# Semaphore accounting for the down-projection weight loads of the MoE phase, across the sync and activation streams

A Trainium2 kernel in raw Bass, reviewed for correctness before it was run.

## The reference

~~~python
import math
import jax, jax.numpy as jnp
from jax import lax
import numpy as np
D_MODEL = 1024
BATCH = 1
SEQ = 512
DEPTH = 2
DEC_BATCH = 1
DEC_SEQ = 32
PAST_LEN = 256
CHUNK = 64
Q_BLOCK = 128
HEAD_DIM = 64
N_DIFF_HEADS = D_MODEL // 256
N_SB_HEADS = D_MODEL // 128
N_FOX_HEADS = D_MODEL // HEAD_DIM
DIFF_W = N_DIFF_HEADS * 2 * HEAD_DIM
SB_W = N_SB_HEADS * HEAD_DIM
FOX_W = N_FOX_HEADS * HEAD_DIM
ROPE_DIM = HEAD_DIM // 4
ROPE_THETA = 500000.0
N_EXPERTS = 16
N_GROUPS = 4
EXPERTS_PER_GROUP = N_EXPERTS // N_GROUPS
TOP_K = 2
D_EXPERT = D_MODEL // 2
N_EVEN = (DEPTH + 1) // 2
N_ODD = DEPTH // 2
FORGET_BIAS_INIT = 3.0
EPS = 1e-6
kernel_name = 'hybrid_stream_diff_sb_fox_moe_step'
def _rmsnorm(x, g):
    xf = x.astype(jnp.float32)
    y = xf * lax.rsqrt(jnp.mean(xf * xf, axis=-1, keepdims=True) + EPS)
    return y.astype(x.dtype) * g
def _rope(x, pos):
    half = ROPE_DIM // 2
    inv = ROPE_THETA ** (-jnp.arange(half, dtype=jnp.float32) / half)
    ang = pos.astype(jnp.float32)[:, None] * inv[None, :]
    cos = jnp.cos(ang)[:, None, None, :]
    sin = jnp.sin(ang)[:, None, None, :]
    xr = x[..., :ROPE_DIM].astype(jnp.float32)
    x1, x2 = xr[..., :half], xr[..., half:]
    rot = jnp.concatenate([x1 * cos - x2 * sin, x2 * cos + x1 * sin], axis=-1)
    return jnp.concatenate([rot.astype(x.dtype), x[..., ROPE_DIM:]], axis=-1)
def _sweep(fn, q_arrays, q_pos):
    T = q_pos.shape[0]
    if T <= Q_BLOCK:
        return fn(*q_arrays, q_pos)
    nb = T // Q_BLOCK
    def split(a):
        return jnp.moveaxis(a.reshape(a.shape[0], nb, Q_BLOCK, *a.shape[2:]), 1, 0)
    xs = (*[split(a) for a in q_arrays], q_pos.reshape(nb, Q_BLOCK))
    out = lax.map(lambda args: fn(*args), xs)
    out = jnp.moveaxis(out, 0, 1)
    return out.reshape(out.shape[0], T, *out.shape[3:])
def _diff_block(q, qpos, k, v, kpos, lam):
    s = jnp.einsum('bqhcd,bkhcd->bchqk', q, k).astype(jnp.float32) * (HEAD_DIM ** -0.5)
    vis = (kpos[None, :] // CHUNK) <= (qpos[:, None] // CHUNK)
    p = jax.nn.softmax(jnp.where(vis, s, -jnp.inf), axis=-1)
    w = p[:, 0] - lam * p[:, 1]
    return jnp.einsum('bhqk,bkhe->bqhe', w.astype(v.dtype), v)
def _sb_block(q, qpos, k, v, kpos):
    z = jnp.einsum('bqhd,bkhd->bhqk', q, k).astype(jnp.float32) * (HEAD_DIM ** -0.5)
    vis = kpos[None, :] < qpos[:, None]
    log_keep = jnp.where(vis, jax.nn.log_sigmoid(-z), 0.0)
    later = lax.cumsum(log_keep, axis=3, reverse=True) - log_keep
    w = jnp.where(vis, jnp.exp(jax.nn.log_sigmoid(z) + later), 0.0)
    return jnp.einsum('bhqk,bkhd->bqhd', w.astype(v.dtype), v)
def _fox_block(q, dq, qpos, k, v, dk, kpos):
    s = jnp.einsum('bqhd,bkhd->bhqk', q, k).astype(jnp.float32) * (HEAD_DIM ** -0.5)
    bias = jnp.moveaxis(dq, 1, 2)[..., :, None] - jnp.moveaxis(dk, 1, 2)[..., None, :]
    vis = kpos[None, :] <= qpos[:, None]
    p = jax.nn.softmax(jnp.where(vis, s + bias, -jnp.inf), axis=-1)
    return jnp.einsum('bhqk,bkhd->bqhd', p.astype(v.dtype), v)
def _even_mixer(h, past, w_in, w_out, lq1, lk1, lq2, lk2, subln_g, layer):
    B, T, _ = h.shape
    P = 0 if past is None else past[0].shape[1]
    qpos = P + jnp.arange(T)
    kpos = jnp.arange(P + T)
    proj = h @ w_in
    aq, ak, av, bq, bk, bv = jnp.split(
        proj, [DIFF_W, 2 * DIFF_W, 3 * DIFF_W, 3 * DIFF_W + SB_W, 3 * DIFF_W + 2 * SB_W], axis=-1)
    aq = _rope(aq.reshape(B, T, N_DIFF_HEADS, 2, HEAD_DIM), qpos)
    ak = _rope(ak.reshape(B, T, N_DIFF_HEADS, 2, HEAD_DIM), qpos).reshape(B, T, N_DIFF_HEADS, 2 * HEAD_DIM)
    av = av.reshape(B, T, N_DIFF_HEADS, 2 * HEAD_DIM)
    bq = bq.reshape(B, T, N_SB_HEADS, HEAD_DIM)
    bk = bk.reshape(B, T, N_SB_HEADS, HEAD_DIM)
    bv = bv.reshape(B, T, N_SB_HEADS, HEAD_DIM)
    rows = (ak, av, bk, bv)
    if past is None:
        ak_all, av_all, bk_all, bv_all = ak, av, bk, bv
    else:
        ak_all = jnp.concatenate([past[0], ak], axis=1)
        av_all = jnp.concatenate([past[1], av], axis=1)
        bk_all = jnp.concatenate([past[2], bk], axis=1)
        bv_all = jnp.concatenate([past[3], bv], axis=1)
    lam_init = 0.8 - 0.6 * math.exp(-0.3 * layer)
    f32 = jnp.float32
    lam = (jnp.exp(jnp.sum(lq1.astype(f32) * lk1.astype(f32)))
           - jnp.exp(jnp.sum(lq2.astype(f32) * lk2.astype(f32))) + lam_init)
    kd = ak_all.reshape(B, P + T, N_DIFF_HEADS, 2, HEAD_DIM)
    a_out = _sweep(lambda qb, pb: _diff_block(qb, pb, kd, av_all, kpos, lam), (aq,), qpos)
    a_out = _rmsnorm(a_out, subln_g) * (1.0 - lam_init)
    b_out = _sweep(lambda qb, pb: _sb_block(qb, pb, bk_all, bv_all, kpos), (bq,), qpos)
    mixed = jnp.concatenate([a_out.reshape(B, T, DIFF_W), b_out.reshape(B, T, SB_W)], axis=-1)
    return mixed @ w_out, rows
def _odd_mixer(h, past, w_in, b_f, w_out):
    B, T, _ = h.shape
    P = 0 if past is None else past[0].shape[1]
    qpos = P + jnp.arange(T)
    kpos = jnp.arange(P + T)
    proj = h @ w_in
    q, k, v, fl = jnp.split(proj, [FOX_W, 2 * FOX_W, 3 * FOX_W], axis=-1)
    q = q.reshape(B, T, N_FOX_HEADS, HEAD_DIM)
    k = k.reshape(B, T, N_FOX_HEADS, HEAD_DIM)
    v = v.reshape(B, T, N_FOX_HEADS, HEAD_DIM)
    logf = jax.nn.log_sigmoid((fl + b_f).astype(jnp.float32))
    rows = (k, v, logf)
    if past is None:
        k_all, v_all, logf_all = k, v, logf
    else:
        k_all = jnp.concatenate([past[0], k], axis=1)
        v_all = jnp.concatenate([past[1], v], axis=1)
        logf_all = jnp.concatenate([past[2].astype(jnp.float32), logf], axis=1)
    dcum = jnp.cumsum(logf_all, axis=1)
    dq = dcum[:, P:]
    o = _sweep(lambda qb, db, pb: _fox_block(qb, db, pb, k_all, v_all, dcum, kpos), (q, dq), qpos)
    return o.reshape(B, T, FOX_W) @ w_out, rows
def _moe(h, w_router, b_router, w_gate, w_up, w_down):
    B, T, D = h.shape
    t = h.reshape(B * T, D)
    s = jax.nn.sigmoid((t @ w_router).astype(jnp.float32))
    sel = s + b_router.astype(jnp.float32)
    grp_score = lax.top_k(sel.reshape(-1, N_GROUPS, EXPERTS_PER_GROUP), TOP_K)[0].sum(-1)
    grp = jnp.argmax(grp_score, axis=-1)
    in_grp = (jnp.arange(N_EXPERTS) // EXPERTS_PER_GROUP)[None, :] == grp[:, None]
    _, idx = lax.top_k(jnp.where(in_grp, sel, -jnp.inf), TOP_K)
    w = jnp.take_along_axis(s, idx, axis=-1)
    w = w / jnp.sum(w, axis=-1, keepdims=True)
    gates = jnp.sum(jax.nn.one_hot(idx, N_EXPERTS, dtype=jnp.float32) * w[..., None], axis=1)
    a = jax.nn.silu(jnp.einsum('nd,edf->nef', t, w_gate)) * jnp.einsum('nd,edf->nef', t, w_up)
    a = a * gates[:, :, None].astype(a.dtype)
    return jnp.einsum('nef,efd->nd', a, w_down).reshape(B, T, D)
def _trunk(x, c, past, wts):
    new_even, new_odd = [], []
    for l in range(DEPTH):
        mod = jax.nn.silu(c) @ wts['w_ada'][l] + wts['b_ada'][l]
        sh1, sc1, g1, sh2, sc2, g2 = [m[:, None, :] for m in jnp.split(mod, 6, axis=-1)]
        h = _rmsnorm(x, wts['norm_mix'][l]) * (1.0 + sc1) + sh1
        i = l // 2
        if l % 2 == 0:
            p = None if past is None else (past['diff_k'][i], past['diff_v'][i], past['sb_k'][i], past['sb_v'][i])
            out, rows = _even_mixer(h, p, wts['w_in_even'][i], wts['w_out_even'][i], wts['diff_lq1'][i],
                                    wts['diff_lk1'][i], wts['diff_lq2'][i], wts['diff_lk2'][i],
                                    wts['diff_subln'][i], l)
            new_even.append(rows)
        else:
            p = None if past is None else (past['fox_k'][i], past['fox_v'][i], past['fox_logf'][i])
            out, rows = _odd_mixer(h, p, wts['w_in_odd'][i], wts['b_forget'][i], wts['w_out_odd'][i])
            new_odd.append(rows)
        x = x + g1 * out
        h = _rmsnorm(x, wts['norm_ffn'][l]) * (1.0 + sc2) + sh2
        x = x + g2 * _moe(h, wts['w_router'], wts['b_router'], wts['w_gate'][l], wts['w_up'][l], wts['w_down'][l])
    y = _rmsnorm(x, wts['norm_final'])
    even = [jnp.stack(r, axis=0) for r in zip(*new_even)]
    odd = [jnp.stack(r, axis=0) for r in zip(*new_odd)]
    return y, even, odd
def setup_inputs(seed: int = 0) -> dict:
    key = jax.random.key(seed)
    ks = iter(jax.random.split(key, 40))
    def nrm(shape, scale=1.0):
        return jax.random.normal(next(ks), shape, jnp.float32) * scale
    D = D_MODEL
    return {
        'x_prompt': nrm((BATCH, SEQ, D)),
        'x_sample': nrm((DEC_BATCH, DEC_SEQ, D)),
        'c_prompt': nrm((BATCH, D)),
        'c_sample': nrm((DEC_BATCH, D)),
        'cache_diff_k': nrm((N_EVEN, DEC_BATCH, PAST_LEN, N_DIFF_HEADS, 2 * HEAD_DIM)),
        'cache_diff_v': nrm((N_EVEN, DEC_BATCH, PAST_LEN, N_DIFF_HEADS, 2 * HEAD_DIM)),
        'cache_sb_k': nrm((N_EVEN, DEC_BATCH, PAST_LEN, N_SB_HEADS, HEAD_DIM)),
        'cache_sb_v': nrm((N_EVEN, DEC_BATCH, PAST_LEN, N_SB_HEADS, HEAD_DIM)),
        'cache_fox_k': nrm((N_ODD, DEC_BATCH, PAST_LEN, N_FOX_HEADS, HEAD_DIM)),
        'cache_fox_v': nrm((N_ODD, DEC_BATCH, PAST_LEN, N_FOX_HEADS, HEAD_DIM)),
        'cache_fox_logf': jax.nn.log_sigmoid(FORGET_BIAS_INIT + nrm((N_ODD, DEC_BATCH, PAST_LEN, N_FOX_HEADS))),
        'w_ada': nrm((DEPTH, D, 6 * D), 0.5 * D ** -0.5),
        'b_ada': nrm((DEPTH, 6 * D), 0.02),
        'norm_mix': 1.0 + nrm((DEPTH, D), 0.02),
        'norm_ffn': 1.0 + nrm((DEPTH, D), 0.02),
        'w_in_even': nrm((N_EVEN, D, 3 * DIFF_W + 3 * SB_W), D ** -0.5),
        'w_out_even': nrm((N_EVEN, DIFF_W + SB_W, D), (DIFF_W + SB_W) ** -0.5),
        'diff_lq1': nrm((N_EVEN, HEAD_DIM), 0.1),
        'diff_lk1': nrm((N_EVEN, HEAD_DIM), 0.1),
        'diff_lq2': nrm((N_EVEN, HEAD_DIM), 0.1),
        'diff_lk2': nrm((N_EVEN, HEAD_DIM), 0.1),
        'diff_subln': 1.0 + nrm((N_EVEN, 2 * HEAD_DIM), 0.02),
        'w_in_odd': nrm((N_ODD, D, 3 * FOX_W + N_FOX_HEADS), D ** -0.5),
        'b_forget': FORGET_BIAS_INIT + nrm((N_ODD, N_FOX_HEADS), 0.1),
        'w_out_odd': nrm((N_ODD, FOX_W, D), FOX_W ** -0.5),
        'w_router': nrm((D, N_EXPERTS), D ** -0.5),
        'b_router': nrm((N_EXPERTS,), 0.01),
        'w_gate': nrm((DEPTH, N_EXPERTS, D, D_EXPERT), D ** -0.5),
        'w_up': nrm((DEPTH, N_EXPERTS, D, D_EXPERT), D ** -0.5),
        'w_down': nrm((DEPTH, N_EXPERTS, D_EXPERT, D), D_EXPERT ** -0.5),
        'norm_final': 1.0 + nrm((D,), 0.02),
    }
def reference(x_prompt, x_sample, c_prompt, c_sample, cache_diff_k, cache_diff_v, cache_sb_k, cache_sb_v,
              cache_fox_k, cache_fox_v, cache_fox_logf, w_ada, b_ada, norm_mix, norm_ffn, w_in_even,
              w_out_even, diff_lq1, diff_lk1, diff_lq2, diff_lk2, diff_subln, w_in_odd, b_forget, w_out_odd,
              w_router, b_router, w_gate, w_up, w_down, norm_final):
    wts = {'w_ada': w_ada, 'b_ada': b_ada, 'norm_mix': norm_mix, 'norm_ffn': norm_ffn,
           'w_in_even': w_in_even, 'w_out_even': w_out_even, 'diff_lq1': diff_lq1, 'diff_lk1': diff_lk1,
           'diff_lq2': diff_lq2, 'diff_lk2': diff_lk2, 'diff_subln': diff_subln, 'w_in_odd': w_in_odd,
           'b_forget': b_forget, 'w_out_odd': w_out_odd, 'w_router': w_router, 'b_router': b_router,
           'w_gate': w_gate, 'w_up': w_up, 'w_down': w_down, 'norm_final': norm_final}
    past = {'diff_k': cache_diff_k, 'diff_v': cache_diff_v, 'sb_k': cache_sb_k, 'sb_v': cache_sb_v,
            'fox_k': cache_fox_k, 'fox_v': cache_fox_v, 'fox_logf': cache_fox_logf}
    y_prompt, (dk_p, dv_p, sk_p, sv_p), (fk_p, fv_p, fl_p) = _trunk(x_prompt, c_prompt, None, wts)
    y_sample, (dk_s, dv_s, sk_s, sv_s), (fk_s, fv_s, fl_s) = _trunk(x_sample, c_sample, past, wts)
    return (y_prompt, y_sample, dk_p, dv_p, sk_p, sv_p, fk_p, fv_p, fl_p,
            dk_s, dv_s, sk_s, sv_s, fk_s, fv_s, fl_s)
_drawn_inputs = setup_inputs
def setup_inputs(seed=0):
    import zlib
    import numpy as np
    out = dict(_drawn_inputs(seed))
    spreads = {}
    factors = {}
    for name, (base, spread) in spreads.items():
        noise = np.random.default_rng([zlib.crc32(name.encode()), seed]).standard_normal(out[name].shape)
        drawn = base * np.exp(spread * noise) if base else spread * noise
        out[name] = __import__('jax').numpy.asarray(drawn.astype(out[name].dtype))
    for name, factor in factors.items():
        out[name] = (out[name] * factor).astype(out[name].dtype)
    return out
~~~

## The kernel before

This version failed with a semaphore race:

~~~text
SemaphoreRace: Activation (I-7822) waits for semaphore $213 mo_wd0 >= 272, which can be met by SP (I-378) (incremented it to 272) and also by SP (I-406) (incremented it to 288): on hardware the wait may pass after either.
~~~

Parts that the change does not touch are left out, as marked.

~~~python
from contextlib import ExitStack
import numpy as np
import concourse.bass as bass
from concourse import mybir
F32 = mybir.dt.float32
F32R = mybir.dt.float32r
BF16 = mybir.dt.bfloat16
I32 = mybir.dt.int32
ALU = mybir.AluOpType
ACT = mybir.ActivationFunctionType
X = mybir.AxisListType.X
P = 128
D = 1024
KD = D // P
SEQ, DEC, PAST = 512, 32, 256
NT = SEQ // P
TILES = NT + 1
TOK = SEQ + DEC
HD = 64
N_DIFF, N_SB, N_FOX = D // 256, D // 128, D // HD
QKV = 3 * D
CB = 512
NE, NG, EPG = 16, 4, 4
DE = D // 2
KE = DE // P
EPS = 1e-6
NEG = -1e30
LAM_INIT = 0.8 - 0.6
MAX_ITEMS = (2 * TOK + NE * (P - 1)) // P + 1
SLOTS = MAX_ITEMS * P
HT_LEN = KD * TOK + P - DEC
# ... lines 32 to 48 left out
def encoder_step(nc, a, out, rope_dram):
    ctx = ExitStack()
    with ctx:
        def sb(name, shape, dt=F32):
            return ctx.enter_context(nc.sbuf_tensor(name, shape, dt))
        def sems(prefix, *names):
            return {n: ctx.enter_context(nc.semaphore(f"{prefix}_{n}")) for n in names}
# ... lines 56 to 65 left out
        moe_in = nc.dram_tensor("moe_in", (TOK, D), F32, kind="Internal").ap()
        moe_out = nc.dram_tensor("moe_out", (2 * TOK, D), F32, kind="Internal").ap()
        mod_rows = nc.dram_tensor("mod_rows", (2, 2, 6 * D), F32, kind="Internal").ap()
# ... lines 69 to 118 left out
        bank = [ctx.enter_context(nc.psum_tensor(f"bank{i}", [P, 512], F32)) for i in range(8)]
        hT = hT_flat[:, 0:KD * TOK].rearrange("p (k c) -> p k c", k=KD)
        hT2_flat = work[:, 0:HT_LEN]
        hT2 = hT2_flat[:, 0:KD * TOK].rearrange("p (k c) -> p k c", k=KD)
        g = sems("g", "settled", "phase", "const", "load_x", "load_small", "load_rest", "load_rope", "pre_w", "setup")
        out_sems = sems("out", "kv0_0", "kv0_1", "kv1_0", "kv1_1", "y")
        phase_no = {"pe": 0, "act": 0, "dve": 0, "pool": 0}
        def phase_end(name, eng):
            phase_no[name] += 1
            eng.drain()
            eng.sem_inc(g["phase"], 1)
            eng.wait_ge(g["phase"], 4 * phase_no[name])
        def settle(eng):
            eng.sem_inc(g["settled"], 1)
        block = ctx.enter_context(nc.Block())
        PH = {}
# ... lines 135 to 187 left out
        def setup_dve(dve):
# ... lines 189 to 192 left out
            for i in range(2):
                lk.do(dve.tensor_tensor(lamv[:, 2 * i, :], lamv[:, 2 * i, :], lamv[:, 2 * i + 1, :], ALU.mult))
                lk.do(dve.reduce_sum(lam[:, i:i + 1], lamv[:, 2 * i, :], X))
            dve.tensor_scalar(subg[:, :], subg[:, :], 1.0 - LAM_INIT, None, ALU.mult)
            phase_end("dve", dve)
        def setup_sync(sp):
# ... lines 199 to 223 left out
        AD = sems("ada", "w0", "w1", "bias", "mv", "part", "sum", "row", "stored", "mix", "ffn", "out")
# ... lines 225 to 292 left out
        def ada_pe(pe):
            pe.sem_inc(AD["w0"], 48)
            pe.sem_inc(AD["w1"], 48)
            for c in range(4):
                if c < 2:
# ... lines 298 to 330 left out
        NORM = sems("norm", "square", "rstd", "scaled", "shifted", "tr", "ev_a", "ev_v", "self", "gain", "shift_v")
        NORM_NO = {"norm_mix0": 0, "norm_ffn0": 1, "norm_mix1": 2, "norm_ffn1": 3}
# ... lines 333 to 341 left out
        EV_A, EV_V = (0, 10, 15, 25), (0, 10, 15, 25)
        def norm_act(act, name):
# ... lines 344 to 359 left out
            phase_end("act", act)
        def row_rstd(act, o, evacuate=None):
            s = NORM
            def square(t):
# ... lines 364 to 458 left out
        RT = sems("rt", "logits", "e", "turned", "self", "mask", "pos", "cnt", "rows", "near", "far", "map", "slots", "h")
# ... lines 460 to 474 left out
        NB, BW = 8, 3 * P
        UNITS = NB * TILES
        DIFF_UNITS = N_DIFF * TILES
        SAMPLE = SEQ
        FU = sems("fu", "raw0", "raw1", "hi", "lo", "mm", "ev_a", "ev_v")
# ... lines 480 to 564 left out
        def key_tiles(i):
            return [(j, P, P * j) for j in range(i + 1)] if i < NT else [(4, P, 0), (5, P, P), (6, DEC, 2 * P)]
        F0 = sems("f0", "past0", "past1", "lam", "rope_self", "roped", "tr", "tr_ev", "o_ev")
        DF = sems("df", "s", "m", "e", "self_v", "w", "pt", "pt_ev", "pv", "sq", "ss", "self_a", "rs", "normed")
        SB = sems("sb", "z", "self_a", "e", "sp", "r", "tri", "w", "pv")
# ... lines 570 to 579 left out
        SB_R = (1, 3, 5, 5, 5)
# ... lines 581 to 1001 left out
        def even_dve(dve):
# ... lines 1003 to 1009 left out
            def diff_weights(u):
# ... lines 1011 to 1014 left out
                lk.do(dve.reciprocal(small[0:r, o + 4:o + 6], small[0:r, o + 2:o + 4]))
                dve.tensor_scalar(small[0:r, o + 5:o + 6], small[0:r, o + 5:o + 6], lam[0:r, 2:3], None, ALU.mult)
                lk.do(dve.tensor_scalar(p[0:r, 0, 0:n], p[0:r, 0, 0:n], small[0:r, o + 4:o + 5], None, ALU.mult))
                dve.scalar_tensor_tensor(out=p[0:r, 0, 0:n], in0=p[0:r, 1, 0:n], scalar=small[0:r, o + 5:o + 6],
                                         in1=p[0:r, 0, 0:n], op0=ALU.mult, op1=ALU.add).then_inc(DF["w"], 1)
# ... lines 1020 to 1125 left out
        FG = sems("fg", "pe", "act", "dve", "self_a")
        FG_PE = {"logits": 1, "past": 2, "turned": 3}
        FG_ACT = {"log": 1, "second": 2, "third": 3, "rows": 4}
        FG_DVE = {"biased": 1, "logf": 2, "second": 3, "rest": 4, "first": 5}
        FX = sems("fx", "past0", "past1", "tr", "tr_ev", "s", "m", "e", "p", "pt", "pt_ev", "pv", "o_ev", "self_v")
# ... lines 1131 to 1378 left out
        def fox_dve(dve):
# ... lines 1380 to 1386 left out
            def normed(u):
# ... lines 1388 to 1393 left out
                for h in range(2):
                    dve.tensor_scalar(fx_p[u % 2][h][0:r, 0:n], fx_p[u % 2][h][0:r, 0:n], small[0:r, c + h:c + h + 1], None,
                                      ALU.mult).then_inc(FX["p"], 1)
            def k_out(i):
# ... lines 1398 to 1411 left out
            dve.wait_ge(g["load_rest"], 64)
            dve.tensor_scalar(fg_y[:, 0:SEQ], bank[7][0:N_FOX, :], bf_t[:, :], None, ALU.add)
            lk.do(dve.tensor_scalar(fg_y[:, SEQ:TOK], bank[6][0:N_FOX, 0:DEC], bf_t[:, :], None, ALU.add))
            dve.wait_ge(FG["pe"], FG_PE["past"])
            dve.tensor_copy(fg_late[:, 0:PAST], bank[5][0:N_FOX, 0:PAST]).then_inc(FG["dve"], 1)
# ... lines 1417 to 1458 left out
        OUT = sems("outp", "w0", "w1", "hi", "lo", "mm", "ev", "add", "add_v")
        o_tmp = arena[:, 0:1024].rearrange("p (u c) -> p u c", u=2)
        out_hi = [ring[:, 2, :], arena[:, 1024:1024 + KD * CB]]
        OUT_PIECES = []
# ... lines 1463 to 1483 left out
                        if k == 0 and u >= 8:
                            pe.wait_ge(s["ev"], 10 * l + u - 7)
                        last = split_product(bank[u % 8][:, :], tile_cols(hT2_flat, k, t), tile_cols(hT_flat, k, t),
                                             hi[:, k, :], lo[:, k, :], k == 0, k == KD - 1)
                        if k == KD - 1:
                            last.then_inc(s["mm"], 1)
            phase_end("pe", pe)
        def kv_stored(eng, l):
            for n in range(2):
                eng.wait_ge(out_sems[f"kv{l}_{n}"], 16 * 2 * NB)
        def out_act(act, l):
            act.activation(r32(hT2_flat[:, KD * TOK:HT_LEN]), ones[:, 0:P - DEC], ACT.Copy)
            for n, hi, low, mix in OUT_PIECES:
                act.wait_ge(OUT[f"w{n}"], 16 * l + 16)
                if n == 1:
                    kv_stored(act, l)
                act.activation(r32(hi), mix, ACT.Copy).then_inc(OUT["hi"], 1)
            phase_end("act", act)
        def out_dve(dve, l):
            s = OUT
            for i, (n, hi, low, mix) in enumerate(OUT_PIECES):
                dve.wait_ge(s["hi"], len(OUT_PIECES) * l + i + 1)
                dve.tensor_tensor(r32(low), mix, f32(hi), ALU.subtract).then_inc(s["lo"], 1)
            kv_stored(dve, l)
            dve.wait_ge(AD["out"], 32 * (l + 1))
            for u in range(2 * TILES):
                n, t = u // TILES, u % TILES
                r = rows(t)
                dve.wait_ge(s["mm"], 10 * l + u + 1)
                if u - 2 in OUT_DVE:
                    dve.wait_ge(s["add_v"], len(OUT_DVE) * l + OUT_DVE.index(u - 2) + 1)
                if u >= 2 and u - 2 in OUT_POOL:
                    dve.wait_ge(s["add"], len(OUT_POOL) * l + OUT_POOL.index(u - 2) + 1)
                dve.tensor_tensor(o_tmp[0:r, u % 2, :], bank[u % 8][0:r, :], bc[0:r, G1, group(t), CB * n:CB * n + CB],
                                  ALU.mult).then_inc(s["ev"], 1)
                if u in OUT_DVE:
                    dve.wait_ge(s["ev"], 10 * l + u + 1)
                    out_add(dve, u).then_inc(s["add_v"], 1)
            phase_end("dve", dve)
        def out_add(eng, u):
            n, t = u // TILES, u % TILES
            r, c = rows(t), slice(CB * n, CB * n + CB)
            return eng.tensor_tensor(x[0:r, t, c], x[0:r, t, c], o_tmp[0:r, u % 2, :], ALU.add)
        OUT_DVE = (5, 7, 9)
        OUT_POOL = [u for u in range(2 * TILES) if u not in OUT_DVE]
        def out_pool(pool, l):
            for i, u in enumerate(OUT_POOL):
                pool.wait_ge(OUT["ev"], 10 * l + u + 1)
                out_add(pool, u).then_inc(OUT["add"], 1)
            phase_end("pool", pool)
        MO = sems("mo", "wg0", "wg1", "wu0", "wu1", "wd0", "wd1", "hi_g", "hi_u", "hi_d", "lo_g", "lo_u", "lo_d",
                  "lop_g", "lop_u", "lop_d", "x", "tx", "xh", "xl", "g", "sg", "u", "a", "at", "ah", "al", "d", "ev", "y", "now_tok", "now_out")
        m_x = arena[:, 0:1024]
        m_xh = arena[:, 1024:2048].rearrange("p (k c) -> p k c", k=KD)
        m_xl = arena[:, 2048:3072].rearrange("p (k c) -> p k c", k=KD)
        m_sg = arena[:, 3072:3584]
        m_a = arena[:, 3584:4096]
        m_ah = arena[:, 4096:4608].rearrange("p (k c) -> p k c", k=KE)
        m_al = arena[:, 4608:5120].rearrange("p (k c) -> p k c", k=KE)
        m_y = arena[:, 8192:9216]
        SLAB = KD * CB
        m_low = {"g": ring[:, 0, :], "u": ring[:, 1, :], "d": ring[:, 2, :]}
        m_high = {"g": hT_flat[:, 0:SLAB], "u": work[:, 0:SLAB], "d": arena[:, 10240:10240 + SLAB]}
        def slab_of(c, last_down):
            return "g" if last_down else c
        def piece(v, q):
            return v[:, SLAB // 4 * q:SLAB // 4 * (q + 1)]
        def item_no(eng, which):
            i = {"first": 0, "last": 1, "end": 2, "last-1": 3}[which]
            return eng.value_load(n_items[0:1, i:i + 1], min_val=(0, 8, 9, 7)[i], max_val=2 * MAX_ITEMS)
        def first_item(eng, l):
            return 0 if l == 0 else item_no(eng, "first")
        def layer_first(eng, l):
            return 0 if l == 0 else eng.value_load(n_items[0:1, 4:5], min_val=9, max_val=MAX_ITEMS)
        def split_high(act, c, n, *pieces, last_down=False):
            v = slab_of(c, last_down)
            for q in pieces:
                if q in (0, 2):
                    act.wait_ge(MO[f"w{c}{q // 2}"], 16 * n if c == "d" else 16 * n + 16)
                act.activation(r32(piece(m_high[v], q)), piece(m_low[v], q), ACT.Copy).then_inc(MO[f"hi_{c}"], 1)
        def split_low(dve, c, n, *pieces, last_down=False):
            v = slab_of(c, last_down)
            for q in pieces:
                dve.wait_ge(MO[f"hi_{c}"], 4 * n + q + 1)
                dve.tensor_tensor(r32(piece(m_low[v], q)), piece(m_low[v], q), f32(piece(m_high[v], q)),
                                  ALU.subtract).then_inc(MO[f"lo_{c}"], 1)
        rt_self = [0]
        rt = arena[:, 5120:9216]
        e_rows = rt[0:NE, 3200:3200 + TOK]
        rt2 = arena[:, 10240:14336]
        slot_hot = rt2[:, 0:1280].rearrange("p (n s) -> p n s", s=P)
        item_ge = rt2[:, 1280:1540].rearrange("p (n i) -> p n i", i=MAX_ITEMS + 1)
        item_hot = rt2[:, 1540:1790].rearrange("p (n i) -> p n i", i=MAX_ITEMS)
        item_val = rt2[:, 1790:2290].rearrange("p (n i) -> p n i", i=2 * MAX_ITEMS)
        row_no, item_0, slot_no = rt2[:, 2290:2300], rt2[:, 2300:2326], rt2[:, 2326:2454]
        slot_of, slot_in, items_below = rt2[:, 2454:2464], rt2[:, 2464:2474], rt2[:, 2474:2484]
        row_of, unused, second = rt2[:, 2484:2509], rt2[:, 2509:2534], rt2[:, 2534:2559]
        assert MAX_ITEMS == 25
        def rv(i, n=TILES * NE):
            return rt[:, 96 * i:96 * i + n]
        def route_pe(pe, l):
            s = RT
            pe.wait_ge(s["e"], l + 1)
            for t in range(TILES):
                last = nc.tensor.transpose(bank[0][0:rows(t), NE * t:NE * t + NE], e_rows[:, cols(t)], ident[0:NE, 0:NE])
            last.then_inc(s["turned"], 1)
            pe.wait_ge(s["mask"], l + 1)
            nc.tensor.matmul(bank[1][:, 0:TILES * NE], before_b[:, :], mask_b[:, :], start=True, stop=False, skip_group_check=True)
            for e in range(TILES):
                m = mask_b[:, NE * e:NE * e + NE].unsqueeze(1).to_broadcast([P, TILES - e, NE])
                last = nc.tensor.matmul(bank[1][:, NE * (e + 1):NE * (TILES + 1)].rearrange("p (t e) -> p t e", e=NE),
                                        ones_b[:, :], m, start=False, stop=e == TILES - 1, skip_group_check=True)
            last.then_inc(s["pos"], 1)
            for c in range(2):
                pe.wait_ge(s[("near", "far")[c]], l + 1)
                for t in range(TILES):
                    r, ct = rows(t), TILES * c + t
                    last = nc.tensor.matmul(bank[2][:, 0:2 * MAX_ITEMS], slot_hot[0:r, ct, :], item_val[0:r, ct, :],
                                            start=ct == 0, stop=ct == 2 * TILES - 1)
            last.then_inc(s["map"], 1)
            phase_end("pe", pe)
        def route_act(act, l):
            s = RT
            act.preload_act_table_set("natural_log_exp_and_others")
            act.wait_ge(s["logits"], l + 1)
            act.activation(e_rows[:, 0:SEQ], bank[6][0:NE, :], ACT.Exp, scale=-1.0)
            act.activation(e_rows[:, SEQ:TOK], bank[7][0:NE, 0:DEC], ACT.Exp, scale=-1.0).then_inc(s["e"], 1)
            first = layer_first(act, l)
            split_high(act, "g", first, 0, 1, 2, 3)
            split_high(act, "u", first, 0, 1)
            phase_end("act", act)
        def route_pool(pool, l):
# ... lines 1616 to 1634 left out
        def item_rows_in(pool, n, i):
            pool.tensor_copy(now_tok[:, :], slot_tok[:, bass.ds(i, 1)]).then_inc(MO["now_tok"], 1)
            pool.wait_ge(MO["now_tok"], n + 1)
            settle(pool)
            pool.indirect_dma_start(m_x, None, moe_in, bass.IndirectOffsetOnAxis(now_tok[:, :], 0),
                                    bounds_check=TOK - 1, oob_is_err=False).then_inc(MO["x"], 16)
        def item_rows_out(pool, n, i):
            pool.tensor_copy(now_out[:, :], slot_out[:, bass.ds(i, 1)]).then_inc(MO["now_out"], 1)
            pool.wait_ge(MO["now_out"], n + 1)
            settle(pool)
            pool.indirect_dma_start(moe_out, bass.IndirectOffsetOnAxis(now_out[:, :], 0), m_y, None,
                                    bounds_check=2 * TOK - 1, oob_is_err=False).then_inc(MO["y"], 16)
        def route_dve(dve, l):
            s = RT
# ... lines 1649 to 1659 left out
            dve.wait_ge(s["turned"], l + 1)
            lk.step(dve.tensor_scalar(sig[:, 0:NT * NE], bank[0][:, 0:NT * NE], 1.0, None, ALU.add))
            lk.do(dve.tensor_scalar(sig[0:DEC, NT * NE:TILES * NE], bank[0][0:DEC, NT * NE:TILES * NE], 1.0, None, ALU.add))
            lk.do(dve.reciprocal(sig, sig))
            lk.do(dve.tensor_tensor(T3(sel, NE), T3(sig, NE), bt(br[:, :], NE), ALU.add))
# ... lines 1665 to 1702 left out
            lk.do(dve.tensor_tensor(st, end, nt_, ALU.subtract))
            lk.do(dve.tensor_scalar(st, st, float(P), None, ALU.mult))
            lk.do(dve.tensor_copy(dst[:, 0:NT * NE], bank[1][:, 0:NT * NE]))
            lk.do(dve.memset(dst[:, NT * NE:TILES * NE], 0.0))
# ... lines 1707 to 1709 left out
                lk.do(dve.tensor_tensor(tmp, dst, oh, ALU.mult))
                lk.do(dve.tensor_reduce(slot_of[:, TILES * c:TILES * (c + 1)], T3(tmp, NE), X, ALU.add))
            n = 2 * TILES
            wide = lambda v, k: v.unsqueeze(2).to_broadcast([P, n, k])
            lk.do(dve.tensor_tensor(item_ge, wide(slot_of, MAX_ITEMS + 1), item_0.unsqueeze(1).to_broadcast([P, n, MAX_ITEMS + 1]), ALU.is_ge))
            lk.step(dve.tensor_reduce(items_below, item_ge[:, :, 1:MAX_ITEMS + 1], X, ALU.add))
            lk.do(dve.tensor_tensor(item_hot, item_ge[:, :, 0:MAX_ITEMS], item_ge[:, :, 1:MAX_ITEMS + 1], ALU.subtract))
            lk.step(dve.scalar_tensor_tensor(out=slot_in, in0=items_below, scalar=-float(P), in1=slot_of, op0=ALU.mult, op1=ALU.add))
            lk.step(dve.tensor_tensor(item_val[:, :, 0:MAX_ITEMS], item_hot, wide(row_no, MAX_ITEMS), ALU.mult))
            lk.do(dve.tensor_tensor(item_val[:, :, MAX_ITEMS:2 * MAX_ITEMS], item_hot,
                                    wide(gates[:, :, :].rearrange("p c t -> p (c t)"), MAX_ITEMS), ALU.mult))
            for c in range(2):
                ct = slice(TILES * c, TILES * (c + 1))
                dve.tensor_tensor(slot_hot[:, ct, :], bt(slot_no, P), be(slot_in[:, ct], P), ALU.is_equal).then_inc(s[("near", "far")[c]], 1)
            dve.wait_ge(s["map"], l + 1)
            lk.step(dve.tensor_copy(slot_gate[:, :], bank[2][:, MAX_ITEMS:2 * MAX_ITEMS]))
            lk.do(dve.tensor_scalar(row_of, bank[2][:, 0:MAX_ITEMS], -1.0, None, ALU.add))
            lk.step(dve.tensor_scalar(unused, row_of, 0.0, 4.0 * TOK, ALU.is_lt, ALU.mult))
            lk.do(dve.tensor_scalar(second, row_of, float(TOK), -float(TOK), ALU.is_ge, ALU.mult))
            lk.do(dve.tensor_tensor(row_of, row_of, unused, ALU.add))
            lk.step(dve.tensor_copy(slot_out[:, :], row_of))
            lk.do(dve.scalar_tensor_tensor(out=slot_tok[:, :], in0=second, scalar=1.0, in1=row_of, op0=ALU.mult, op1=ALU.add))
            dve.drain().then_inc(s["slots"], 1)
            grid = rt[0:1, 2560:2560 + MAX_ITEMS * NE].rearrange("p (n e) -> p n e", e=NE)
            lk.do(dve.tensor_tensor(grid, item[0:1, :].unsqueeze(2).to_broadcast([1, MAX_ITEMS, NE]),
                                    end[0:1, :].unsqueeze(1).to_broadcast([1, MAX_ITEMS, NE]), ALU.is_ge))
            ie = rt[0:1, 2304:2304 + MAX_ITEMS]
            lk.do(dve.tensor_reduce(ie, grid, X, ALU.add))
            lk.do(dve.tensor_scalar(ie, ie, float(NE - 1), None, ALU.min))
            lk.do(dve.tensor_copy(item_expert[:, :], ie))
            lk.step(dve.tensor_copy(n_items[:, 0:1], total[:, :]))
            lk.step(dve.tensor_scalar(n_items[:, 1:2], end[0:1, NE - 1:NE], total[:, :], 1.0, ALU.add, ALU.subtract))
            lk.step(dve.tensor_tensor(n_items[:, 2:3], end[0:1, NE - 1:NE], total[:, :], ALU.add))
            lk.do(dve.tensor_scalar(n_items[:, 3:4], end[0:1, NE - 1:NE], total[:, :], 2.0, ALU.add, ALU.subtract))
            lk.do(dve.tensor_tensor(total[:, :], total[:, :], end[0:1, NE - 1:NE], ALU.add))
            if l == 0:
                lk.do(dve.tensor_copy(n_items[:, 4:5], total[:, :]))
            rt_self[0] += lk.n
            first = layer_first(dve, l)
            split_low(dve, "g", first, 0, 2, 3)
            split_low(dve, "u", first, 0)
            phase_end("dve", dve)
        def moe_sync(sp, l):
            s = MO
            slabs = {"g": (a["w_gate"][l], KD), "u": (a["w_up"][l], KD), "d": (a["w_down"][l], KE)}
            def load(c, e, last_down=False):
                w, k = slabs[c]
                w = w[bass.ds(e, 1), :, :].rearrange("a (p k) c -> p (a k) c", k=k)
                for h in range(2):
                    sp.dma_start(m_low[slab_of(c, last_down)][:, SLAB // 2 * h:SLAB // 2 * (h + 1)].rearrange("p (k c) -> p k c", k=k // 2),
                                 w[:, k // 2 * h:k // 2 * (h + 1), :]).then_inc(s[f"w{c}{h}"], 16)
            sp.wait_ge(g["phase"], PH[f"out{l}"])
            for c in "gud":
                load(c, 0)
            o = NORM_NO[f"norm_ffn{l}"]
            sp.wait_ge(NORM["shifted"], 3 * o + 3)
            sp.wait_ge(NORM["shift_v"], 2 * o + 2)
            sp.dma_start(moe_in[0:SEQ, :].rearrange("(t p) d -> p t d", p=P), h_rows[:, 0:NT, :]).then_inc(RT["h"], 16)
            sp.dma_start(moe_in[SEQ:TOK, :], h_rows[0:DEC, NT, :]).then_inc(RT["h"], 16)
            sp.wait_ge(g["phase"], PH[f"route{l}"])
            first, last, end = first_item(sp, l), item_no(sp, "last"), item_no(sp, "end")
            def expert(n):
                i = nc.s_assert_within(n - first, 0, MAX_ITEMS - 1, skip_runtime_bounds_check_because="n is an item of this layer")
                return sp.value_load(item_expert[0:1, bass.ds(i, 1)], min_val=0, max_val=NE - 1)
            def turn(n, down):
                e = expert(n + 1)
                sp.wait_ge(s["g"], n + 1)
                load("g", e)
                sp.wait_ge(s["u"], n + 1)
                load("u", e)
                if down:
                    e = expert(n)
                    sp.wait_ge(s["d"], n)
                    load("d", e)
            turn(first, False)
            with sp.Fori(first + 1, last) as n:
                turn(n, True)
            e = expert(last)
            sp.wait_ge(s["g"], last + 1)
            load("d", e, last_down=True)
            sp.wait_ge(s["y"], 16 * end)
            for t in range(TILES):
                if t < NT:
                    sp.dma_start(arena[:, 2 * D * t:2 * D * (t + 1)].rearrange("p (c d) -> p c d", c=2),
                                 moe_out.rearrange("(c n) d -> n c d", c=2)[P * t:P * (t + 1), :, :]).then_inc(CO[f"y{t}"], 32)
                else:
                    for c in range(2):
                        sp.dma_start(c_y[t][c][0:DEC, :], moe_out[TOK * c + SEQ:TOK * (c + 1), :]).then_inc(CO[f"y{t}"], 16)
        def moe_pe(pe, l):
            s = MO
            first, last = first_item(pe, l), item_no(pe, "last")
            def turn_rows(n):
                pe.wait_ge(s["x"], 16 * n + 16)
                settle(pe)
                xk = m_x.rearrange("p (j k) -> p k j", k=KD)
                for half in range(2):
                    for k in range(4):
                        last_ = nc.tensor.transpose(bank[half][:, P * k:P * k + P], xk[:, 4 * half + k, :], ident[:, :])
                    last_.then_inc(s["tx"], 1)
            def wait_piece(c, n, q):
                if q == 1:
                    pe.wait_ge(s[f"lop_{c}"], n if c == "d" else n + 1)
                else:
                    pe.wait_ge(s[f"lo_{c}"], 3 * n + (1, 0, 2, 3)[q])
            def gate_or_up(c, n):
                if c == "g":
                    pe.wait_ge(s["xh"], 2 * n + 2)
                    pe.wait_ge(s["xl"], 2 * n + 2)
                    pe.wait_ge(s["sg"], n)
                else:
                    pe.wait_ge(s["a"], n)
                acc = bank[2 if c == "g" else 3][:, :]
                hi, lo = (r32(v[c].rearrange("p (k c) -> p k c", k=KD)) for v in (m_high, m_low))
                for k in range(KD):
                    if k % 2 == 0:
                        wait_piece(c, n, k // 2)
                    last_ = split_product(acc, r32(m_xh[:, k, :]), r32(m_xl[:, k, :]), hi[:, k, :], lo[:, k, :],
                                          k == 0, k == KD - 1)
                last_.then_inc(s[c], 1)
            def turn_act(n):
                pe.wait_ge(s["a"], n + 1)
                settle(pe)
                ak = m_a.rearrange("p (j k) -> p k j", k=KE)
                for k in range(KE):
                    last_ = nc.tensor.transpose(bank[6][:, P * k:P * k + P], ak[:, k, :], ident[:, :])
                last_.then_inc(s["at"], 1)
            def down_before(n, last_down=False):
                pe.wait_ge(s["al"], n)
                hi, lo = (r32(v[slab_of("d", last_down)].rearrange("p (k c) -> p k c", k=KE)) for v in (m_high, m_low))
                for k in range(KE):
                    wait_piece("d", n, k)
                    for h in range(2):
# ... lines 1842 to 1859 left out
            turn_act(last)
            down_before(last + 1, last_down=True)
            phase_end("pe", pe)
        def moe_act(act, l):
            s = MO
            act.preload_act_table(ACT.Silu)
            first, last = first_item(act, l), item_no(act, "last")
            if l == 0:
                act.sem_inc(s["hi_d"], 4)
            def split(c, n, *pieces):
                split_high(act, c, n, *pieces)
            def rows_high(n):
                for half in range(2):
                    act.wait_ge(s["tx"], 2 * n + half + 1)
                    act.activation(r32(m_xh[:, 4 * half:4 * half + 4, :]),
                                   bank[half][:, :].rearrange("p (k c) -> p k c", k=4), ACT.Copy).then_inc(s["xh"], 1)
            def silu(n):
                act.wait_ge(s["g"], n + 1)
                act.wait_ge(s["a"], n)
                act.activation(m_sg, bank[2][:, :], ACT.Silu).then_inc(s["sg"], 1)
            def act_high_before(n):
                act.wait_ge(s["at"], n)
                act.activation(r32(m_ah), bank[6][:, :].rearrange("p (k c) -> p k c", k=KE), ACT.Copy).then_inc(s["ah"], 1)
            def results_before(n, stored):
                act.wait_ge(s["d"], n)
                if stored is not None:
                    act.wait_ge(s["y"], 16 * stored)
                i = nc.s_assert_within(n - 1 - first, 0, MAX_ITEMS - 1, skip_runtime_bounds_check_because="n - 1 is an item of this layer")
                for h in range(2):
                    act.activation(m_y[:, CB * h:CB * h + CB], bank[4 + h][:, :], ACT.Copy,
                                   scale=slot_gate[:, bass.ds(i, 1)]).then_inc(s["ev"], 1)
            rows_high(first)
            def turn(n, before, stored=None):
                if before:
                    act_high_before(n)
                split("u", n, 2, 3)
                silu(n)
                if before:
                    split("d", n, 0, 1, 2, 3)
                split("g", n + 1, 0, 1)
                act.wait_ge(s["u"], n + 1)
                rows_high(n + 1)
                split("g", n + 1, 2, 3)
                if before:
                    results_before(n, stored)
                split("u", n + 1, 0, 1)
            turn(first, False)
            turn(first + 1, True)
            last_1 = item_no(act, "last-1")
            with act.Fori(first + 1, last_1) as m:
                turn(m + 1, True, m)
            act_high_before(last)
            split("u", last, 2, 3)
            silu(last)
            split("d", last, 0, 1, 2, 3)
            split_high(act, "d", last + 1, 0, 1, 2, 3, last_down=True)
            results_before(last, last_1)
            act_high_before(last + 1)
            results_before(last + 1, last)
            phase_end("act", act)
        def moe_dve(dve, l):
            s = MO
            first, last = first_item(dve, l), item_no(dve, "last")
            if l == 0:
                dve.sem_inc(s["lo_d"], 3)
            def split(c, n, *pieces):
                split_low(dve, c, n, *pieces)
            def rows_low(n):
                for half in range(2):
                    dve.wait_ge(s["xh"], 2 * n + half + 1)
                    k = slice(4 * half, 4 * half + 4)
                    dve.tensor_tensor(r32(m_xl[:, k, :]), bank[half][:, :].rearrange("p (k c) -> p k c", k=4),
                                      f32(m_xh[:, k, :]), ALU.subtract).then_inc(s["xl"], 1)
            def product(n):
                dve.wait_ge(s["u"], n + 1)
                dve.wait_ge(s["sg"], n + 1)
                dve.wait_ge(s["at"], n)
                dve.tensor_tensor(m_a, bank[3][:, :], m_sg, ALU.mult).then_inc(s["a"], 1)
            def act_low_before(n):
                dve.wait_ge(s["ah"], n)
                dve.tensor_tensor(r32(m_al), bank[6][:, :].rearrange("p (k c) -> p k c", k=KE), f32(m_ah),
                                  ALU.subtract).then_inc(s["al"], 1)
            rows_low(first)
            def turn(n, before):
                if before:
                    act_low_before(n)
                split("u", n, 2, 3)
                if before:
                    split("d", n, 0, 2, 3)
                split("g", n + 1, 0)
                rows_low(n + 1)
                product(n)
                split("g", n + 1, 2, 3)
                split("u", n + 1, 0)
            turn(first, False)
            with dve.Fori(first + 1, last) as n:
                turn(n, True)
            act_low_before(last)
            split("u", last, 2, 3)
            split("d", last, 0, 2, 3)
            product(last)
            split_low(dve, "d", last + 1, 0, 2, 3, last_down=True)
            act_low_before(last + 1)
            phase_end("dve", dve)
        def moe_pool(pool, l):
            first, last = first_item(pool, l), item_no(pool, "last")
            def split(c, n, last_down=False):
                v = slab_of(c, last_down)
                pool.wait_ge(MO[f"hi_{c}"], 4 * n + 2)
                settle(pool)
                pool.tensor_tensor(r32(piece(m_low[v], 1)), piece(m_low[v], 1), f32(piece(m_high[v], 1)),
                                   ALU.subtract).then_inc(MO[f"lop_{c}"], 1)
            def item(n):
                return nc.s_assert_within(n - first, 0, MAX_ITEMS - 1, skip_runtime_bounds_check_because="n is an item of this layer")
            def rows_in(n):
                pool.wait_ge(MO["tx"], 2 * n)
                item_rows_in(pool, n, item(n))
            def rows_out_before(n):
                pool.wait_ge(MO["ev"], 2 * n)
                item_rows_out(pool, n - 1, item(n - 1))
            def turn(n, more_rows):
# ... lines 1981 to 1996 left out
            split("d", last)
            split("d", last + 1, last_down=True)
            rows_out_before(last)
            rows_out_before(last + 1)
            phase_end("pool", pool)
        CO = sems("co", "y0", "y1", "y2", "y3", "y4", "self", "acc", "sum")
        c_y = [[arena[:, D * (2 * t + c):D * (2 * t + c + 1)] for c in range(2)] for t in range(NT)]
        c_y.append([arena[:, 8192:9216], arena[:, 14336:15360]])
        CO_POOL = (1, 3)
# ... lines 2006 to 2133 left out
_INS = ["x_prompt", "x_sample", "c_prompt", "c_sample", "cache_diff_k", "cache_diff_v", "cache_sb_k", "cache_sb_v",
# ... lines 2135 to 2145 left out
def _rope_table():
    pos = np.concatenate([np.arange(SEQ), PAST + np.arange(DEC)]).astype(np.float32)
    half = HD // 4 // 2
    inv = np.float32(500000.0) ** (-np.arange(half, dtype=np.float32) / np.float32(half))
    ang = pos[:, None] * inv[None, :].astype(np.float32)
    return np.concatenate([np.cos(ang), np.sin(ang)], axis=1).astype(np.float32)
def kernel(**inputs):
# ... lines 2153 to 2156 left out
    for name in _INS:
        v = np.ascontiguousarray(inputs[name])
        arrays[f"in_{name}"] = v
        args[name] = nc.dram_tensor(f"in_{name}", v.shape, mybir.dt.from_np(v.dtype), kind="ExternalInput").ap()
    table = _rope_table()
    arrays["rope_table"] = table
    rope_dram = nc.dram_tensor("rope_table", table.shape, F32, kind="ExternalInput").ap()
    outs = {}
    for name, shape in _outs():
        outs[name] = nc.dram_tensor(f"out_{name}", shape, F32, kind="ExternalOutput").ap()
# ... lines 2167 to 2170 left out
~~~

## The change

The last item's down-projection weights go into the gate slab, so their load can start before the previous down load has been consumed. The change gives that load its own pair of semaphores, `wl0` and `wl1`, so that waits on `wd0` and `wd1` only count loads into the ordinary down slab. The sync engine then adds 16 to each `wd` semaphore at the end of a layer, which keeps the running item count valid for the next layer. The activation engine waits for the last load by layer number.

~~~diff
--- before.py
+++ after.py
@@ -1530,9 +1530,9 @@
             for i, u in enumerate(OUT_POOL):
                 pool.wait_ge(OUT["ev"], 10 * l + u + 1)
                 out_add(pool, u).then_inc(OUT["add"], 1)
             phase_end("pool", pool)
-        MO = sems("mo", "wg0", "wg1", "wu0", "wu1", "wd0", "wd1", "hi_g", "hi_u", "hi_d", "lo_g", "lo_u", "lo_d",
+        MO = sems("mo", "wg0", "wg1", "wu0", "wu1", "wd0", "wd1", "wl0", "wl1", "hi_g", "hi_u", "hi_d", "lo_g", "lo_u", "lo_d",
                   "lop_g", "lop_u", "lop_d", "x", "tx", "xh", "xl", "g", "sg", "u", "a", "at", "ah", "al", "d", "ev", "y", "now_tok", "now_out")
         m_x = arena[:, 0:1024]
         m_xh = arena[:, 1024:2048].rearrange("p (k c) -> p k c", k=KD)
         m_xl = arena[:, 2048:3072].rearrange("p (k c) -> p k c", k=KD)
@@ -1554,13 +1554,16 @@
         def first_item(eng, l):
             return 0 if l == 0 else item_no(eng, "first")
         def layer_first(eng, l):
             return 0 if l == 0 else eng.value_load(n_items[0:1, 4:5], min_val=9, max_val=MAX_ITEMS)
-        def split_high(act, c, n, *pieces, last_down=False):
-            v = slab_of(c, last_down)
+        def split_high(act, c, n, *pieces, last_down=None):
+            v = slab_of(c, last_down is not None)
             for q in pieces:
                 if q in (0, 2):
-                    act.wait_ge(MO[f"w{c}{q // 2}"], 16 * n if c == "d" else 16 * n + 16)
+                    if last_down is not None:
+                        act.wait_ge(MO[f"wl{q // 2}"], 16 * last_down + 16)
+                    else:
+                        act.wait_ge(MO[f"w{c}{q // 2}"], 16 * n if c == "d" else 16 * n + 16)
                 act.activation(r32(piece(m_high[v], q)), piece(m_low[v], q), ACT.Copy).then_inc(MO[f"hi_{c}"], 1)
         def split_low(dve, c, n, *pieces, last_down=False):
             v = slab_of(c, last_down)
             for q in pieces:
@@ -1756,9 +1759,9 @@
                 w, k = slabs[c]
                 w = w[bass.ds(e, 1), :, :].rearrange("a (p k) c -> p (a k) c", k=k)
                 for h in range(2):
                     sp.dma_start(m_low[slab_of(c, last_down)][:, SLAB // 2 * h:SLAB // 2 * (h + 1)].rearrange("p (k c) -> p k c", k=k // 2),
-                                 w[:, k // 2 * h:k // 2 * (h + 1), :]).then_inc(s[f"w{c}{h}"], 16)
+                                 w[:, k // 2 * h:k // 2 * (h + 1), :]).then_inc(s[f"wl{h}" if last_down else f"w{c}{h}"], 16)
             sp.wait_ge(g["phase"], PH[f"out{l}"])
             for c in "gud":
                 load(c, 0)
             o = NORM_NO[f"norm_ffn{l}"]
@@ -1787,8 +1790,10 @@
             e = expert(last)
             sp.wait_ge(s["g"], last + 1)
             load("d", e, last_down=True)
             sp.wait_ge(s["y"], 16 * end)
+            for h in range(2):
+                sp.sem_inc(s[f"wd{h}"], 16)
             for t in range(TILES):
                 if t < NT:
                     sp.dma_start(arena[:, 2 * D * t:2 * D * (t + 1)].rearrange("p (c d) -> p c d", c=2),
                                  moe_out.rearrange("(c n) d -> n c d", c=2)[P * t:P * (t + 1), :, :]).then_inc(CO[f"y{t}"], 32)
@@ -1911,9 +1916,9 @@
             act_high_before(last)
             split("u", last, 2, 3)
             silu(last)
             split("d", last, 0, 1, 2, 3)
-            split_high(act, "d", last + 1, 0, 1, 2, 3, last_down=True)
+            split_high(act, "d", last + 1, 0, 1, 2, 3, last_down=l)
             results_before(last, last_1)
             act_high_before(last + 1)
             results_before(last + 1, last)
             phase_end("act", act)
~~~

## The check

The check is the build for the chip, then a run in the instruction-level simulator with its race detector on. The run must end, and the outputs must be finite and agree with the reference within bounds. The ways it can end:

A. it passes
B. a data race: two accesses to the same memory (SBUF, PSUM or DRAM) that nothing orders, a PSUM bank conflict among them
C. a semaphore race: a wait that different increments can meet, or an increment or clear that is not ordered with a wait and can change what the wait sees
D. deadlock or hang: instructions wait on each other for ever, whether the build finds the cycle, the simulator stops, or the run times out
E. NaN or inf turns up in an output or on the way
F. wrong values: finite, but they differ from the reference by more than the check allows
G. a read of memory that was never written or still holds another tile's data, or an access out of bounds
H. the build refuses the kernel: no space, an operand or instruction that the hardware rules do not allow, or a check of the builder such as low-precision accumulation
I. the chip stops the program with an error

## The review, before the run

**The old failure.** In the loop, `load("d", e)` for item n follows `sp.wait_ge(s["d"], n)`. The down matmul of item n-1 is therefore finished, and ACT's wait for that item has passed. The last load only followed `sp.wait_ge(s["g"], last + 1)`. ACT's `split("d", last, ...)`, which waits for `wd0 >= 16*last`, could still be pending, so two loads on one semaphore were in flight together. The Trainium skill's "DMA: Bandwidth & Descriptors" says that two DMAs in flight on one semaphore can satisfy each other's waits. The last load now increments `wl{h}` instead.

**Counts on `wd`, layer 0, last = 17.** `load(c, 0)` gives 16. The loop runs n = 1..16 and adds 16 each time, reaching 272. ACT's largest wait is `16*last` = 272, and only the load of item 16 can meet it. The new `sp.sem_inc(s[f"wd{h}"], 16)` then brings the count to 288 = 16·18.

**Counts on `wd`, layer 1.** Here first = 18. The initial load raises `wd` to 304. ACT's first wait is `16*(first + 1)` = 304, so it is met exactly. The next down load waits for `d >= first + 1`, which lies behind that ACT wait. Without the added increment this wait would have been met one load late.

**Order of the new increment.** It follows `sp.wait_ge(s["y"], 16 * end)`. The full `y` count needs the last scatter, issued by Pool after `ev`, which ACT increments after its `wd0` and `wd1` waits in program order. No earlier wait is concurrent with it. Layer 1's initial load is issued later on the same SP stream, so the increment and the DMA are ordered too. Layer 1's own increment has no waiter left.

**Counts on `wl`.** There is one DMA per half per layer: 16, then 32. ACT waits for `16 * last_down + 16` with `last_down=l`, which is 16 and then 32. The test `is not None` handles l = 0 correctly. `split_low` and Pool's `split` keep their boolean argument, and neither touches the load semaphores.

**Downstream counters.** `hi_d`, `lo_d` and `lop_d` still use n = last+1. With the initial `hi_d` += 4 and `lo_d` += 3, the formulas `4n+q+1` and `3n+1..3` continue across the layer boundary. They are unchanged and consistent.

**Slab reuse.** The last load overwrites `m_low["g"]` after `g >= last + 1`. The gate matmul has then read both halves, and it itself waited for the ACT, DVE and Pool splits. `m_high["g"]` is overwritten only after `wl`, hence after the same point. This is safe.

**Deadlock.** The last load needs only g of item `last`. ACT waits for `wl` before `results_before(last, last_1)`. SP can issue the load without that evacuation, because its previous requirement is `d >= last-1`. Pool's `split("d", last + 1, ...)` needs `hi_d`, which ACT supplies before it needs any later store. No cycle was found in the visible code.

**Other load semaphores.** `wg` and `wu` reloads wait for `g` or `u >= n+1`, which imply that ACT's wait for item n has passed. `y` has one scatter in flight at a time. Neither shows the old pattern.

**Build.** `mo_wd0` is $213, so `mo_wg0` is 209. `MO` grows from 31 to 33 names and `CO` adds 8, so the last id becomes 249, within the skill's 256 if the omitted code adds few more. `sem_inc` on a semaphore that appears to be a DMA one has a precedent in `pe.sem_inc(AD["w0"], 48)`.

**Numerics.** Addresses, operands and the order of arithmetic are unchanged.

**Least trusted place.** It is the compensating `sem_inc` on a semaphore that DMAs also increment. The counts and the `y` chain close it. What remains is code after the old stopping point, including layer 1, which the earlier run may never have reached.

Chances: A 81%, B 4%, C 6%, D 3%, E 1%, F 2%, G 1%, H 2%, I 0%.

Forecast: A

## The result

The version passed the check. It also gave the right result on a Trainium2 chip.

## Why

**The race that stopped the version before.** The message names a wait for `mo_wd0 >= 272` that increments to 272 and to 288 could both meet. In layer 0 the first down load gives 16. The loop `with sp.Fori(first + 1, last) as n:` adds one load for each n from 1 to last − 1, so `wd0` ends at 16·last. The old last load took it to 16·(last + 1). The figures 272 and 288 therefore give last = 17.

A down load inside the loop follows `sp.wait_ge(s["d"], n)`, which lies behind ACT's wait for the previous load. The wait added before the last load is `sp.wait_ge(s["g"], last + 1)`, which says nothing about ACT's `split("d", last, 0, 1, 2, 3)`; nor does the earlier `d >= last - 1` in the same stream. That early issue was possible because the load goes into the gate slab.

**What separates the two now.** The last load increments `s[f"wl{h}" if last_down else f"w{c}{h}"]`, so in layer 0 no further load reaches `wd0` after 272. ACT waits for `16 * last_down + 16`, which is 16 in layer 0 and 32 in layer 1. Each `wl` semaphore receives one load per layer, so the counts match. A truth test on `last_down` would have failed for layer 0, where l is 0. `is not None` avoids that in both the slab choice and the wait.

**Why the missing 16 must be put back.** ACT waits on `wd` with the running item number, `16 * n`. Layer 1 starts at first = 18, and its first down wait is the one with n = 19, at 304. The added `sp.sem_inc(s[f"wd{h}"], 16)` brings 272 to 288, and layer 1's opening load brings it to 304.

Without the increment the count would stand at 288. In SP's order the opening load comes first, then the loop load behind `d >= 19`. In ACT's order `split("d", 19)` comes before the split values that the down product of item 18 needs. ACT would wait for the loop load, and the loop load would wait for that product. By the code this is a hang (not run). It takes `d` to rise by one per item; the line that increments it is left out.

**Why the place of the increment is safe.** It stands after `sp.wait_ge(s["y"], 16 * end)`. The last scatter waits for the last `ev` count of the layer, which ACT reaches after all its `wd` waits of the layer. Placed directly after the last load, the increment could have met the pending wait for 272, and the old race would have returned in another form (not run). The next layer's opening load is later in the same SP stream.

**Slab contents.** The last load overwrites the gate slab only after `g >= last + 1`, when the last gate product has read it. The change leaves this line as it was. The derived counters `hi_d`, `lo_d` and `lop_d` are also untouched.

**What stays open.** The pass covers the item counts of the inputs that were run. The formulas are symbolic in first and last, but other counts are not run. No run isolates any one of the change's edits.

## On a chip

This version also gave the right result on a Trainium2 chip; other item counts stay open, for which nothing is shown. The Trainium skill's "DMA: Bandwidth & Descriptors" says that a DMA's completion arrives as partial increments from several DMA engines, so the `wd` and `wl` waits depend on the code keeping one load in flight on each of these semaphores.

## The review in hindsight

The forecast was right. The deciding step was the count "288 = 16·18" after the new increment, followed by 304 after layer 1's opening load, together with the order argument that the increment follows the full `y` count and hence all of ACT's `wd` waits.

One real flaw: "Without the added increment this wait would have been met one load late." It would not have been met at all, as the code reads. The sentence before it already notes that the next down load "lies behind that ACT wait", so the later load could not have arrived. The right conclusion was a hang, which makes the compensating increment a matter of progress and not only of bookkeeping. This does not affect the forecast, since the increment is present.

## What to carry to other kernels

When a load may be issued before the wait on the previous load has passed and while that load may still be in flight, give it its own semaphore, because a shared count then lets either load satisfy the wait. When an increment is moved off a semaphore whose waits use a running count, recompute the first wait of the next phase with real numbers and restore the difference. Put the restoring increment behind something that proves every earlier wait on that semaphore has passed, and check how it is ordered against the next phase's loads and waits on it.
